# A change to a kernel

A Trainium2 kernel in raw Bass. Each change is traced through the code before it is run; then its result is given, and at the end why.

## The inputs

From the reference program:

~~~python
D_MODEL = 1024
BATCH = 1
SEQ = 256
DEPTH = 1
MEM_LEN = 256
D_MIX = D_MODEL
SSD_DIM = D_MIX // 2
SSD_HEAD_DIM = 64
SSD_HEADS = SSD_DIM // SSD_HEAD_DIM
SSD_GROUPS = 2
SSD_STATE = 64
CONV_K = 4
CHUNK = 128
SB_DIM = D_MIX - SSD_DIM
SB_HEAD_DIM = 64
SB_HEADS = SB_DIM // SB_HEAD_DIM
Q_BLOCK = 128
XA_HEADS = 4
XA_HEAD_DIM = 128
XA_DIM = XA_HEADS * XA_HEAD_DIM
D_FF = 4 * D_MODEL
EPS = 1e-5
GN = SSD_GROUPS * SSD_STATE
CONV_DIM = SSD_DIM + 2 * GN
IN_DIM = SSD_DIM + CONV_DIM + SSD_HEADS + 3 * SB_DIM
DEPTH_2 = 2
N_MIXERS = 2
N_CONV_LAYERS = (DEPTH_2 + N_MIXERS - 1) // N_MIXERS
N_NSA_LAYERS = DEPTH_2 // N_MIXERS
CONV_WIDTH = 31
N_HEADS = 16
HEAD_DIM = 64
N_KV = 4
GROUP = N_HEADS // N_KV
ROT_DIM = HEAD_DIM // 4
ROPE_THETA = 500000.0
CMP_LEN = 32
CMP_STRIDE = 16
CMP_HIDDEN = 256
SEL_LEN = 64
SEL_TOPK = 16
WINDOW = 512
D_FF_2 = 2816
FFN_CONV_WIDTH = 3
EPS_2 = 1e-6
PROJ_SIZES = (N_HEADS * HEAD_DIM,) + (N_KV * HEAD_DIM,) * 6 + (3 * N_HEADS,)
def setup_inputs(seed=0):
    out = dict(first_inputs(seed))
    for name, value in second_inputs(seed + 1).items():
        if name != "x":
            out[name + "_2"] = value
    return out
def setup_inputs(seed=0):
    import zlib
    import numpy as np
    out = dict(_drawn_inputs(seed))
    spreads = {}
    factors = {'conv_b': 3.416,
     'ssd_norm_g': 4.237,
     'sb_norm_g': 4.076,
     'norm_xa_g': 8.0,
     'norm_mem_g': 8.0,
     'norm_ff_g': 3.09,
     'conv_b_pw1_2': 3.88,
     'conv_ln_b_2': 4.075,
     'nsa_q_norm_2': 8.0,
     'nsa_kc_norm_2': 8.0,
     'nsa_ks_norm_2': 8.0,
     'nsa_kw_norm_2': 8.0,
     'nsa_pe_k_2': 8.0,
     'ffn_b_dw_2': 4.377}
    for name, (base, spread) in spreads.items():
        noise = np.random.default_rng([zlib.crc32(name.encode()), seed]).standard_normal(out[name].shape)
        drawn = base * np.exp(spread * noise) if base else spread * noise
        out[name] = __import__('jax').numpy.asarray(drawn.astype(out[name].dtype))
    for name, factor in factors.items():
        out[name] = (out[name] * factor).astype(out[name].dtype)
    return out
~~~

## The kernel

This version passes the check below. Parts that the changes do not touch are left out, as marked.

~~~python
from contextlib import ExitStack
import numpy as np
import concourse.bass as bass
from concourse import mybir
P = 128
T = 256
TT = T // P
D = 1024
KD = D // P
CH = 1024
RAW = 6
SPL = 4
AHEAD = 3
SSD_TILES, SSD_HEADS, SB_HEADS = 4, 8, 8
XA_HEADS = 4
# ... lines 16 to 22 stand in the diff
F32 = mybir.dt.float32
F32R = mybir.dt.float32r
ALU = mybir.AluOpType
ACT = mybir.ActivationFunctionType
AX = mybir.AxisListType.X
LAYERS = [("xbc", 6), ("q", 4), ("k", 4), ("z", 4), ("v", 4), ("mem_k", 4), ("mem_v", 4), ("w_out", 8),
          ("xq", 4), ("xo", 4), ("ff", 2 * FF_TILES), ("pw1", 16), ("pw2", 8), ("ffn0", 3 * UP_TILES),
          ("nsa_kc", 2), ("nsa_vc", 2), ("nsa_ks", 2), ("nsa_kw", 2), ("nsa_q", 2),
          ("ck_w1", 4), ("cv_w1", 4), ("nsa_q2", 6), ("nsa_v", 4), ("nsa_out", 8), ("ffn1", 3 * UP_TILES)]
START = {}
_n = 0
for _name, _count in LAYERS:
    START[_name] = _n
    _n += _count
# ... lines 37 to 43 stand in the diff
_n = 0
for _name, _count in VECTORS:
    VCOL[_name] = _n
    _n += _count
# ... lines 48 to 54 stand in the diff
    CCOL[_name] = _n
    _n += _count
N_CONST = _n
SMALLS = [("w_dt", 8 * 8), ("w_gate", 8 * 48), ("ck_w2", 2 * P), ("cv_w2", 2 * P)]
SCOL = {}
# ... lines 60 to 64 left out
NORMS = ["mix", "mem", "ssd", "sb", "xa", "ff", "final", "mix2_0", "ln", "ffn2_0", "mix2_1", "ffn2_1"]
# ... lines 66 to 73 left out
PREPS = ["mix", "xa", "ff", "mix2_0", "ffn2_0", "mix2_1", "ffn2_1"]
PREP = {n: i for i, n in enumerate(PREPS)}
GAIN = {"mix": "mix_g", "xa": "xa_g", "ff": "ff_g", "mix2_0": "mix2_g", "mix2_1": "mix2_g",
# ... lines 77 to 79 left out
SUMMED = ["xa", "ff", "ffn2_0", "ffn2_1"]
def program(nc, x_d, mem_d, stream_d, vec_d, const_d, small_d, out_d):
    stack = ExitStack()
    with stack:
# ... lines 84 to 86 left out
        def sem(name):
            if name not in sems:
                sems[name] = stack.enter_context(nc.semaphore(name))
            return sems[name]
# ... lines 91 to 98 left out
        VEC = sb("VEC", [P, N_VEC])
# ... lines 100 to 108 left out
        def group(specs):
            inner = ExitStack()
            got = {n: sb(n, s, dt, inner) for n, s, dt in specs}
            inner.close()
            return got
        A = group([("XP", [P, 6, T + 4], F32), ("CV", [P, 6, T], F32), ("XB", [P, 6, T], F32),
# ... lines 115 to 129 left out
        XC = MEM[:, 4:8, :].rearrange("p k t -> p (k t)").rearrange("p (a n) -> p a n", a=2)
        XCD = CV[:, 4:6, :].rearrange("p k t -> p (k t)")
        CBM, ACL, DS, DSX = (A[n] for n in ("CBM", "ACL", "DS", "DSX"))
        ST = SQ[:, 7]
        SBE = MEM[:, 0:4, :].rearrange("p k t -> p (k t)").rearrange("p (a n) -> p a n", a=2)
# ... lines 135 to 144 stand in the diff
        GU, UH, UL, TA, APD, CA, SA, VA = (C[n] for n in ("GU", "UH", "UL", "TA", "AP_", "CA", "SA", "VA"))
        E = group([("HS", [P, 6, 2, T], F32),
                   ("QN", [P, 8, T], F32), ("QP", [P, 8, T], F32), ("KN", [P, 2, T], F32), ("KR", [P, 4, T], F32),
                   ("KCV", [P, 4, T], F32), ("CBUF", [P, 2, 4, T], F32),
                   ("NV", [P, TT, 512], F32), ("GT", [P, TT, 48], F32), ("RSN", [P, TT], F32),
# ... lines 150 to 156 left out
        big = stack.enter_context(nc.psum_tensor("big", [P, 4, 512], F32))
# ... lines 158 to 164 left out
        dve_chain, act_chain, pool_chain = sem("dve_chain"), sem("act_chain"), sem("pool_chain")
        def vec(name, i=0):
            return VEC[:, VCOL[name] + i:VCOL[name] + i + 1]
        def gain(name, k):
            return vec(GAIN[name], 8 * int(name[-1]) + k if name[-2] == "_" else k)
        def x_count(name, k):
            return 8 * (PREP[name] - 1) + k + 1
        def con(name, a=0, b=None):
            w = dict(CONSTS)[name]
            return CON[:, CCOL[name] + a:CCOL[name] + (w if b is None else b)]
# ... lines 175 to 179 left out
        for name, count in [("xbc", 6), ("q", 4), ("k", 4), ("z", 4), ("v", 2), ("mem_k", 4), ("mem_v", 2),
                            ("w_out", 8), ("xq", 4), ("xo", 8), ("ff", FF_TILES), ("pw1", 16), ("pw2", 8),
# ... lines 182 to 185 left out
        def ff_up(j):
            return START["ff"] + (0 if j == 0 else 2 * j - 1)
        def ff_down(j):
            return START["ff"] + (2 * j + 2 if j < FF_TILES - 1 else 2 * FF_TILES - 1)
        class Chain:
            def __init__(self, eng, sem_):
                self.eng, self.sem, self.base, self.k, self.turn, self.per = eng, sem_, 0, 0, None, 0
            def add(self, ins):
                self.k += 1
                ins.then_inc(self.sem, 1)
                return self.value()
# ... lines 197 to 199 left out
            def link(self, ins):
                self.eng.wait_ge(self.sem, self.add(ins))
# ... lines 202 to 210 left out
        class Splitter:
# ... lines 212 to 217 left out
            def in_loop(self, turn, per_turn, cs):
                self.one(turn, per_turn, cs)
# ... lines 220 to 223 left out
        XSTAT = DSX[:, :].rearrange("p (s a t) -> p s a t", s=3, a=2)
# ... lines 225 to 267 left out
        def pe_nsa(pe, tile, token_part, three, rstd_columns, chunk_ready, acc_ready):
            def head_sums(n):
# ... lines 270 to 273 left out
                pe.matmul(mis[:, 0, 0:w], con("block_ones"), SH[:, n % 2, 0:w], start=True, stop=True,
                          skip_group_check=True).then_inc(sem("hn_ps"), 1)
            def rotate(n):
# ... lines 277 to 280 left out
                pe.matmul(mis[:, 1, 0:T], con("rope"), x, start=True, stop=True,
# ... lines 282 to 309 left out
            def turn_hidden():
                pe.wait_ge(sem("h1t_done"), 2)
                for i in range(4):
                    ins = pe.transpose(big[:, 0, P * i:P * i + 60], H1T[0:60, i // 2, P * (i % 2):P * (i % 2) + P],
                                       con("ident")[0:60, 0:60])
# ... lines 315 to 358 left out
            def scores(i):
# ... lines 360 to 363 left out
                for q, o, n in ((slice(P, T), 0, T), (slice(0, P), T, P)):
                    for e in range(2):
                        h = slice(64 * e, 64 * e + 64)
# ... lines 367 to 372 left out
            def turn(i):
# ... lines 374 to 376 left out
                for e in range(2):
                    for b in range(3):
                        c = (b + 1) % 3
                        ins = pe.transpose(mis[:, e, c * P:c * P + P], PP(i)[:, e, b * P:b * P + P], con("ident"))
                ins.then_inc(sem("at_t"), 1)
            def outputs(i):
                j, br = i // 2, i % 2
                o = acc[:, j % 2, 0:T]
                if br == 0:
                    q = slice(32 * (j % 4), 32 * (j % 4) + 32)
# ... lines 387 to 399 left out
            def turn_compressed():
                pe.wait_ge(acc_free, TILE["nsa_out"])
                pe.wait_ge(sem("pc_done"), 1)
                for s_ in range(2):
                    for tt in range(TT):
                        ins = pe.transpose(acc[:, 1, s_ * T + tt * P:s_ * T + tt * P + P],
                                           PC.rearrange("p (t j) n -> p t (j n)", t=2)[:, tt, s_ * P:s_ * P + P],
                                           con("ident"))
# ... lines 408 to 417 left out
        def act_nsa(act, ch, sp, rstd):
# ... lines 419 to 444 left out
            def z_high(kv):
                act.wait_ge(sem("zf_done"), kv + 1)
                act.activation(ZH[:, kv], ZF[:, kv], ACT.Copy).then_inc(sem("zh_done"), 1)
# ... lines 448 to 478 left out
            for i in range(STEPS + 5):
                if i < STEPS:
# ... lines 481 to 483 left out
                    for e in range(2):
                        for tt, (a, b) in ((1, (0, T)), (0, (T, P + T))):
                            ins = act.activation(PP(i)[:, e, a:b], big[:, 2 * (i % 2) + e, a:b], ACT.Exp,
                                                 bias=RM3[:, i % 3, e, 2 - 2 * tt:3 - 2 * tt],
# ... lines 488 to 491 left out
                if i == 2:
                    act.wait_ge(sem("pct_ps"), 1)
                    act.activation(PCT.rearrange("p s t -> p (s t)"), acc[:, 1, :], ACT.Copy).then_inc(sem("pct_done"), 1)
                if i >= 6 and i % 2 == 0:
                    j = (i - 6) // 2
                    act.wait_ge(sem("at_o"), 2 * j + 2)
                    act.activation(YH[:, j], acc[:, j % 2, 0:T], ACT.Copy).then_inc(yh_ready, 1)
        def dve_nsa(dve, ch, sp, used, scaled, rstd_done):
# ... lines 500 to 502 left out
            dve.tensor_copy(NCR[:, :, :], con("neg_causal").unsqueeze(1).broadcast_to([P, 2, P])).then_inc(
# ... lines 504 to 514 left out
            def rotated(n):
# ... lines 516 to 519 left out
                link(dve.tensor_tensor(T1[:, n % 2], x, con("cos"), ALU.mult))
                dve.wait_ge(sem("rope_ps"), n + 1)
                dve.tensor_tensor(T2[:, n % 2], mis[:, 1, 0:T], con("sin"), ALU.mult).then_inc(sem("hrot_read"), 1)
                if n < 4:
                    dve.wait_ge(sem("hrot_read"), n + 1)
                    dve.tensor_tensor(KR[:, n], T1[:, n % 2], T2[:, n % 2], ALU.add).then_inc(sem("kr_done"), 1)
            def positions(kv):
# ... lines 527 to 533 left out
                dve.wait_ge(dve_chain, last)
# ... lines 535 to 545 left out
            def hidden_turned():
# ... lines 547 to 556 left out
                dve.wait_ge(dve_chain, last)
                dve.sem_inc(sem("hrep_done"), 1)
            def compressed():
# ... lines 560 to 562 left out
                dve.tensor_tensor(VB[:, :, :], big[:, 1, 0:T].rearrange("p (s d) -> p s d", s=2),
                                  con("v_mask").unsqueeze(1).broadcast_to([P, 2, P]), ALU.mult).then_inc(sem("vb_done"), 1)
# ... lines 565 to 649 left out
        def pool_nsa(pool):
# ... lines 651 to 655 left out
            for n in range(4, NORMED):
                pool.wait_ge(sem("hrot_read"), n + 1)
                pool.tensor_tensor(QP[:, n - 4], T1[:, n % 2], T2[:, n % 2], ALU.add).then_inc(sem("hp_done"), 1)
            for i in range(STEPS):
# ... lines 660 to 665 left out
                for c, n, tt in ((0, 2, 1), (2, 1, 0)):
                    pool.tensor_tensor(g[:, :, c:c + n], inverse[:, :, tt:tt + 1].broadcast_to([P, 2, n]),
                                       gate[:, :, tt:tt + 1].broadcast_to([P, 2, n]), ALU.mult).then_inc(sem("at_rg"), 1)
# ... lines 669 to 674 left out
        def _(sp):
            sp.dma_start(VEC[:], vec_d).then_inc(sem("vec_loaded"), 16)
# ... lines 677 to 702 left out
        def _(pe):
# ... lines 704 to 726 left out
            def rstd_columns(out, name):
                pe.wait_ge(rstd_ready, NORM[name] + 1)
                for tt in range(TT):
                    ins = pe.matmul(out[:, tt:tt + 1], RS[:, tt * P:tt * P + P], con("ident", 0, 1), start=True, stop=True,
                                    skip_group_check=True)
                ins.then_inc(sem("rst_ps"), 1)
            def tile(c, t, hi, lo, base=None, slot=None, bank=None, first=False, norm=None):
# ... lines 734 to 736 left out
                if not first:
# ... lines 738 to 746 left out
            def token_part(c0, t0, hi, lo, i, halves=range(2)):
                if i == 0 and 0 in halves:
# ... lines 749 to 751 left out
                if 0 in halves:
                    chunk_ready(c)
                for k in halves:
# ... lines 755 to 762 left out
                if 1 in halves:
# ... lines 764 to 775 left out
            for j in range(6):
                c = START["xbc"] + j
                tile(c, j, XH, XL, base=xl0 if j == 0 else None, first=j < 2, norm="mix" if j == 0 else None)
# ... lines 779 to 797 left out
            for c in range(TT):
                for j in range(4):
                    ins = pe.transpose(big[:, c, j * P:j * P + P], XB[:, j, c * P:c * P + P], con("ident"))
                ins.then_inc(sem("xs_ps"), 1)
            for c in range(TT):
                for g in range(2):
                    h = slice(64 * g, 64 * g + 64)
# ... lines 805 to 807 left out
            pe.transpose(big[:, 3, 256:384], XB[:, 4, 0:P], con("ident")).then_inc(sem("bt_ps"), 1)
# ... lines 809 to 811 left out
            for c in range(TT):
                pe.matmul(mis[:, 1, 32 + 8 * c:40 + 8 * c], con("tri"), AN[:, c, :], start=True, stop=True,
# ... lines 814 to 818 left out
            for c in range(TT):
                for h in range(8):
                    ins = pe.matmul(big[:, 2 * c + h // 4, (h % 4) * P:(h % 4 + 1) * P], ABC[:, c, h, :], con("tri"),
# ... lines 822 to 840 left out
            def within(c, h):
                p = h // 2
                half = slice(64 * (h % 2), 64 * (h % 2) + 64)
# ... lines 844 to 846 left out
            def carried(h):
                p, gs = h // 2, slice(64 * (h // 4), 64 * (h // 4) + 64)
                half = slice(64 * (h % 2), 64 * (h % 2) + 64)
# ... lines 850 to 863 left out
            def later(h):
                pe.wait_ge(sem("sb_sp"), h + 1)
                z, s = big[:, h % 2, :], SBP[:, h % 2, :]
                pe.matmul(z[:, 0:T], con("neg_upto"), s[:, 0:T], start=False, stop=True, skip_group_check=True)
                pe.matmul(z[:, P:T], con("neg_ones"), s[:, T:T + P], start=False, stop=True, skip_group_check=True)
                pe.matmul(z[:, T:T + P], con("neg_upto"), s[:, T:T + P], start=False, stop=True,
                          skip_group_check=True).then_inc(sem("sb_c"), 1)
            def outputs(h):
                half, p = slice(64 * (h % 2), 64 * (h % 2) + 64), h // 2
# ... lines 873 to 879 left out
            for i in range(SB_HEADS + 2):
# ... lines 881 to 884 left out
                if i < SB_HEADS - 2:
                    token_part(START["mem_v"], TILE["mem_v"], YH, YL, i // 2 + 1, halves=[i % 2])
# ... lines 887 to 903 left out
            def xa_turn(h):
# ... lines 905 to 907 left out
                for m in range(2):
                    for tt in range(TT):
                        ins = pe.transpose(big[:, 2, m * T + tt * P:m * T + tt * P + P],
                                           SEG_P(h)[:, tt, m * P:m * P + P], con("ident"))
# ... lines 912 to 942 left out
            def wide(c, slot, us, first, last):
                chunk_ready(c)
                for m in range(KD):
                    o = big[:, m // 2, (m % 2) * T:(m % 2) * T + T]
                    ins = three(o, slot, m * P, UH[:, us], UL[:, us], first and m % 2 == 0, last)
# ... lines 948 to 951 left out
            C0, T0 = START["ff"], TILE["ff"]
            tile(C0, T0, XH, XL, base=(xl_ready, 8 * PREP["ff"]))
            summed_squares("ff")
# ... lines 955 to 971 left out
            sum_squares("final")
            acc_ready(TILE["pw1"])
            idle_passes(TILE["pw1"], 11)
            def gated(j):
# ... lines 976 to 996 stand in the diff
                return pe.matmul(mis[:, 1, 0:T], ONES[:, :], CX[:, j], start=j == 0, stop=j == KD - 1,
# ... lines 998 to 1011 stand in the diff
            acc_ready(TILE["pw2"])
            idle_passes(TILE["pw2"], 18)
            for j in range(KD):
                tile(START["pw2"] + j, TILE["pw2"] + j, YH, YL, base=(yl_ready, Y_BASE["pw2"]) if j == 0 else None)
            def ffn(i):
# ... lines 1017 to 1021 left out
                def step(c, tl, uc, cs, ts, us, first):
                    tile(c, tl, XH, XL, slot=cs % SPL, bank=ts % 2)
                    tile(c + 1, tl + 1, XH, XL, slot=(cs + 1) % SPL, bank=(ts + 1) % 2)
                    pe.wait_ge(u_low, uc)
                    wide(c + 2, (cs + 2) % SPL, us % 2, first, False)
                for t, js in turns_of_up(pe):
                    cs, ts, us = C0 + 3 * js - 1, T0 + 2 * js, base_u + js
                    step(plus(t, 12, cs), plus(t, 8, ts), plus(t, 4, us), cs, ts, js - 1, js == 1)
# ... lines 1030 to 1039 left out
        def _(act):
            ch = Chain(act, act_chain)
            link = ch.link
            def high(turn, per, cs):
                act.wait_ge(raw_loaded[cs % RAW], plus(turn, 16 * per // RAW, 16 * (cs // RAW + 1)))
                if cs >= SPL:
                    act.wait_ge(w_used, plus(turn, per, cs - SPL + 1))
                act.activation(WH[:, cs % SPL], WR[:, cs % RAW], ACT.Copy).then_inc(w_high, 1)
            sp = Splitter(high)
            def prep_one(name, k):
# ... lines 1050 to 1053 left out
                act.activation(XH[:, k], X[:, k], ACT.Copy, scale=gain(name, k)).then_inc(xh_ready, 1)
# ... lines 1055 to 1058 left out
            def rstd(name, out):
                act.wait_ge(nps_ready, NORM[name] + 1)
                e = EPS[:, int(NORM[name] > NORM["final"]):int(NORM[name] > NORM["final"]) + 1]
                link(act.activation(LNV[:, :], mis[:, 0, 0:T], ACT.Ln, bias=e, scale=1.0 / NORM_DIM.get(name, D)))
                act.activation(out[:, :], LNV[:, :], ACT.Exp, scale=-0.5).then_inc(rstd_ready, 1)
            def y_high(stage, k):
                act.wait_ge(gy_ready, GY_BASE[stage] + k + 1)
                act.activation(YH[:, k], GY[:, k], ACT.Copy).then_inc(yh_ready, 1)
# ... lines 1067 to 1073 left out
            link(act.activation(EAL[:, :], VEC[:, VCOL["a_log"]:VCOL["a_log"] + 8], ACT.Exp))
# ... lines 1075 to 1094 left out
            act.activation(DTE[:, :, :], DTE[:, :, :], ACT.Ln, bias=1.0).then_inc(sem("dte_done"), 1)
# ... lines 1096 to 1105 left out
            def sb_soft(h):
# ... lines 1107 to 1110 left out
                act.activation(e, e, ACT.Ln, bias=1.0).then_inc(sem("sb_ln"), 1)
# ... lines 1112 to 1140 left out
            def xa_exp(h):
                act.wait_ge(sem("xa_nm"), h + 1)
                for tt in range(TT):
                    ch.add(act.activation(SEG_P(h)[:, tt, :], big[:, h % 2, tt * T:tt * T + T], ACT.Exp,
                                          bias=XSTAT[:, 0, h % 2, tt:tt + 1], accum_out=XSTAT[:, 1, h % 2, tt:tt + 1]))
                act.wait_ge(act_chain, ch.value())
                act.sem_inc(sem("xa_p"), 1)
            for i in range(XA_HEADS + 3):
# ... lines 1149 to 1152 left out
                if 2 <= i <= XA_HEADS + 1:
                    h = i - 2
                    act.wait_ge(sem("xa_t"), h + 1)
                    act.activation(XPT(h).rearrange("p m t -> p (m t)"), big[:, 2, :],
                                   ACT.Copy).then_inc(sem("xa_pt"), 1)
                if i >= 3:
                    h = i - 3
                    act.wait_ge(sem("xa_o"), h + 1)
                    act.activation(YH[:, h], XO(h), ACT.Copy).then_inc(yh_ready, 1)
            for i in range(4):
                sp.to(START["xo"] + i + 1 + AHEAD)
                prep_one("ff", 2 * i)
                prep_one("ff", 2 * i + 1)
            gu_ready, u_high = sem("gu_ready"), sem("u_high")
            def u_split(turn, per, us):
                act.wait_ge(gu_ready, plus(turn, per, us + 1))
                act.activation(UH[:, us % 2], GU[:, us % 2], ACT.Copy).then_inc(u_high, 1)
            C0 = START["ff"]
            sp.to(C0 + 1 + AHEAD)
            rstd("ff", RS)
# ... lines 1173 to 1185 left out
                sp.to(C0 + 2 * j + 1 + AHEAD)
            sp.to(START["pw1"] + AHEAD)
            for k in range(KD):
                if k % 2 == 0:
                    act.wait_ge(sem("x_res"), k // 2 + 1)
# ... lines 1191 to 1200 stand in the diff
            for j in range(8):
                sp.to(C0 + 2 * j + 1 + AHEAD)
                act.wait_ge(acc_free, TILE["pw1"] + 2 * j + 1)
# ... lines 1204 to 1212 stand in the diff
                act.activation(SQ[:, k], CX[:, k], ACT.Square).then_inc(sq_ready, 1)
            rstd("ln", RS2)
            for k in range(KD):
                act.wait_ge(gy_ready, GY_BASE["pw2"] + k + 1)
                silu = ch.add(act.activation(GY[:, k], GY[:, k], ACT.Silu, bias=vec("ln_b", k), scale=vec("ln_g", k)))
                if k >= 1:
                    act.wait_ge(act_chain, silu - 1)
                    act.activation(YH[:, k - 1], GY[:, k - 1], ACT.Copy).then_inc(yh_ready, 1)
            act.wait_ge(act_chain, silu)
            act.activation(YH[:, KD - 1], GY[:, KD - 1], ACT.Copy).then_inc(yh_ready, 1)
# ... lines 1223 to 1225 left out
            def ffn(i):
# ... lines 1227 to 1237 left out
                for t, js in turns_of_up(act):
                    cs = C0 + 3 * js - 1
                    if isinstance(t, int):
                        sp.to(cs + 2 + AHEAD)
                        silu(0, js)
                        u_split(0, 0, base_u + js)
                        sp.to(cs + 3 + AHEAD)
                    else:
                        sp.in_loop(t, 12, cs + 3)
                        sp.in_loop(t, 12, cs + 4)
                        silu(t, js)
                        u_split(t, 4, base_u + js)
                        sp.in_loop(t, 12, cs + 5)
# ... lines 1251 to 1255 left out
            act_nsa(act, ch, sp, rstd)
# ... lines 1257 to 1261 left out
        def _(dve):
            ch = Chain(dve, dve_chain)
            link = ch.link
            def low(turn, per, cs):
                dve.wait_ge(w_high, plus(turn, per, cs + 1))
                dve.tensor_tensor(WL[:, cs % SPL], WR[:, cs % RAW], WH[:, cs % SPL].bitcast(F32),
# ... lines 1268 to 1281 left out
            def add_square(name, k, before=[0]):
# ... lines 1283 to 1285 left out
                if k > 1:
                    dve.wait_ge(dve_chain, before[0])
                ins = dve.tensor_tensor(SSUM[:, :], SQ[:, 0] if k == 1 else SSUM[:, :], SQ[:, k], ALU.add)
                if k < KD - 1:
                    before[0] = ch.add(ins)
                else:
                    ins.then_inc(sem("ssum_ready"), 1)
            def residual(ts, k, name):
                dve.tensor_tensor(X[:, k], acc[:, ts % 2, 0:T], X[:, k], ALU.add).then_inc(x_ready, 1)
# ... lines 1295 to 1311 left out
            def conv_in(j):
                x = lambda i: XP[:, j, i:i + T]
                w = lambda i: vec("conv_w", 4 * j + i)
                link(dve.tensor_scalar(CV[:, j], x(0), w(0), vec("conv_b", j), ALU.mult, ALU.add))
                for i in range(1, 4):
                    ins = dve.scalar_tensor_tensor(CV[:, j], x(i), w(i), CV[:, j], ALU.mult, ALU.add)
# ... lines 1318 to 1333 left out
            for j in range(4):
                sp.to(START["k"] + j + 1 + AHEAD)
                used(START["k"] + j)
                for e in range(2):
                    h = slice(64 * e, 64 * e + 64)
                    ins = dve.tensor_tensor(KT[h, e, j], acc[h, (TILE["k"] + j) % 2, 0:T], RS[h, :], ALU.mult)
                ins.then_inc(acc_free, 1)
                for k in (2 * j, 2 * j + 1):
                    dve.scalar_tensor_tensor(GY[:, k], MEM[:, k], vec("mem_g", k), RS2[:, :], ALU.mult,
# ... lines 1343 to 1356 left out
            for tt in range(TT):
                ins = dve.scalar_tensor_tensor(DTR[:, tt], mis[:, 1, tt * 8:tt * 8 + 8], RST[:, tt:tt + 1],
                                               VEC[:, VCOL["dt_bias"]:VCOL["dt_bias"] + 8], ALU.mult, ALU.add)
# ... lines 1360 to 1364 left out
            link(dve.scalar_tensor_tensor(DT[:, :, :], DTR[:, :, :], 0.0, DTE[:, :, :], ALU.max, ALU.add))
            link(dve.scalar_tensor_tensor(AN[:, :, :], DT[:, :, :], -1.0,
                                          EAL[:, :].unsqueeze(1).broadcast_to([P, TT, 8]), ALU.mult, ALU.mult))
            dve.sem_inc(sem("an_done"), 1)
            dve.tensor_copy(ABC.rearrange("p c h l -> p (c h) l"),
                            AN.rearrange("p c h -> p (c h)").unsqueeze(2).broadcast_to([P, 16, P])).then_inc(
# ... lines 1371 to 1376 left out
            for c in range(TT):
                dve.wait_ge(sem("xs_ps"), c + 1)
                link(dve.tensor_tensor(XC[:, c].rearrange("p (h d) -> p h d", h=8),
                                       big[:, c, :].rearrange("p (h d) -> p h d", h=8),
                                       DT[:, c, :].unsqueeze(2).broadcast_to([P, 8, 64]), ALU.mult))
# ... lines 1382 to 1384 left out
            dve.tensor_tensor(CBM.rearrange("p (c g) s -> p g c s", c=2),
                              big[:, 2:4, 0:T].rearrange("p g (c s) -> p g c s", c=2),
                              con("tri").unsqueeze(1).unsqueeze(1).broadcast_to([P, 2, 2, P]),
# ... lines 1388 to 1394 left out
            dve.tensor_tensor(XCD[:, :].rearrange("p (h d) -> p h d", h=8), XC[:, 0].rearrange("p (h d) -> p h d", h=8),
                              DS[:, :].unsqueeze(2).broadcast_to([P, 8, 64]), ALU.mult).then_inc(sem("xcd_done"), 1)
# ... lines 1397 to 1403 left out
            for c in range(TT):
                mem_key(2 + c)
                dve.wait_ge(sem("seg_exp"), c + 1)
                dve.tensor_tensor(MM[c].rearrange("p (g e) l -> p g e l", g=2),
                                  SEG[c].rearrange("p (g e) l -> p g e l", g=2),
                                  CBM[:, 2 * c:2 * c + 2, :].unsqueeze(2).broadcast_to([P, 2, 4, P]),
                                  ALU.mult).then_inc(sem("mm_done"), 1)
            for g in range(2):
                gs = slice(64 * g, 64 * g + 64)
                link(dve.tensor_tensor(CE[gs, :, :], XB[gs, 5, P:T].unsqueeze(1).broadcast_to([64, 4, P]),
# ... lines 1414 to 1418 left out
            strict = con("strict").unsqueeze(1).broadcast_to([P, 2, P])
            def softplus(h):
                dve.wait_ge(sem("sb_ln"), h + 1)
                s = SBP[:, h % 2, :]
                link(dve.scalar_tensor_tensor(s[:, 0:384], big[:, h % 2, 0:384], 0.0, SBE[:, h % 2, 0:384],
                                              ALU.max, ALU.add))
# ... lines 1425 to 1428 left out
            for p in range(4):
                link(dve.scalar_tensor_tensor(XP[:, p, 0:T], XB[:, p], vec("d_skip", p),
                                              big[:, 2 + p // 2, (p % 2) * T:(p % 2) * T + T], ALU.mult, ALU.add))
# ... lines 1432 to 1447 left out
            for i in range(SB_HEADS + 1):
# ... lines 1449 to 1461 left out
                if i == 5:
                    rstd_done("ssd")
                    for k in range(4):
                        dve.scalar_tensor_tensor(GY[:, k], YS(k), vec("ssd_g", k), RS2[:, :], ALU.mult,
# ... lines 1466 to 1468 left out
            for k in range(4):
                dve.scalar_tensor_tensor(GY[:, 4 + k], OS[:, k], vec("sb_g", k), RS2[:, :], ALU.mult,
# ... lines 1471 to 1476 left out
            for i in range(XA_HEADS + 3):
                if 2 <= i <= XA_HEADS + 1:
# ... lines 1479 to 1481 left out
                    dve.tensor_tensor(SEG_P(h), SEG_P(h), XSTAT[:, 2, h % 2, :].unsqueeze(2).broadcast_to([P, TT, T]),
# ... lines 1483 to 1500 left out
            for i in range(4):
                dve.wait_ge(sem("xo_half"), i + 1)
                residual(TILE["xo"] + 2 * i, 2 * i, "ff")
                sp.to(START["xo"] + i + 1 + AHEAD)
                used(START["xo"] + i)
                residual(TILE["xo"] + 2 * i + 1, 2 * i + 1, "ff")
                after_residual(2 * i, "ff")
                after_residual(2 * i + 1, "ff")
            gu_ready, u_low = sem("gu_ready"), sem("u_low")
            def hidden(turn, per, js):
                ts = TILE["ff"] + js
# ... lines 1512 to 1516 left out
            C0 = START["ff"]
            sp.to(C0 + 1 + AHEAD)
            rstd_done("ff")
# ... lines 1520 to 1536 left out
            sp.to(START["pw1"] + AHEAD)
            def add_wide(c, layer, ready, count=1, norm=None):
                for b in range(4):
# ... lines 1540 to 1544 left out
                    dve.tensor_tensor(x, big[:, b, :], x, ALU.add).then_inc(ready, count)
# ... lines 1546 to 1552 left out
            rstd_done("final")
            for k in range(KD):
                dve.scalar_tensor_tensor(X[:, k], X[:, k], vec("final_g", k), RS2[:, :], ALU.mult,
                                         ALU.mult).then_inc(x_ready, 1)
                if k > 0:
# ... lines 1558 to 1563 stand in the diff
                used(START["pw1"] + 2 * j)
                scaled(SG[:, j % 2], TILE["pw1"] + 2 * j, wait=False)
                sp.to(START["pw1"] + 2 * j + 1 + AHEAD)
            def value_half(j):
                sp.to(START["pw1"] + 2 * j + 2 + AHEAD)
                used(START["pw1"] + 2 * j + 1)
                scaled(AT[:, j % 2], TILE["pw1"] + 2 * j + 1, wait=False)
# ... lines 1571 to 1618 stand in the diff
                dve.tensor_tensor(CX[:, k], CX[:, k], MU[:, :], ALU.subtract).then_inc(sem("cx_centred"), 1)
            rstd_done("ln")
            for k in range(KD):
                dve.tensor_tensor(GY[:, k], CX[:, k], RS2[:, :], ALU.mult).then_inc(gy_ready, 1)
            for j in range(KD):
                used(START["pw2"] + j)
                t = TILE["pw2"] + j
                dve.scalar_tensor_tensor(X[:, j], acc[:, t % 2, 0:T], vec("b_pw2", j), X[:, j], ALU.add,
                                         ALU.add).then_inc(x_ready, 1)
                after_residual(j, "ffn2_0")
                sp.to(START["pw2"] + j + 1 + AHEAD)
            def ffn(i):
                C0, T0 = START[f"ffn{i}"], TILE[f"ffn{i}"]
                base_u, base_s = FF_TILES + i * UP_TILES, i * UP_TILES
                def step(turn, js, ca):
                    def w(q):
                        col = VCOL["fconv"] + 4 * (i * UP_TILES + js) + q
                        return VEC[:, col:col + 1] if isinstance(turn, int) else VEC[:, bass.ds(turn * 16 + col, 1)]
# ... lines 1637 to 1644 left out
                    ch.link(dve.tensor_scalar(CA[:, s], APD[:, s, 0:T], w(0), w(3), ALU.mult, ALU.add))
                    ch.link(dve.scalar_tensor_tensor(CA[:, s], APD[:, s, 1:1 + T], w(1), CA[:, s], ALU.mult, ALU.add))
                    dve.scalar_tensor_tensor(CA[:, s], APD[:, s, 2:2 + T], w(2), CA[:, s], ALU.mult,
                                             ALU.add).then_inc(sem("fconv_done"), 1)
# ... lines 1649 to 1664 left out
                for t, js in turns_of_up(dve, ch, 8):
# ... lines 1666 to 1675 left out
            dve_nsa(dve, ch, sp, used, scaled, rstd_done)
            for j in range(KD):
                used(START["nsa_out"] + j)
                residual(TILE["nsa_out"] + j, j, "ffn2_1")
                after_residual(j, "ffn2_1")
                sp.to(START["nsa_out"] + j + 1 + AHEAD)
            dve.memset(APD[:, :, 0:2], 0.0)
            ffn(1)
# ... lines 1684 to 1692 stand in the diff
                    pool.tensor_scalar(G[:, k], X[:, k], gain(name, k), None, ALU.mult).then_inc(sem("g_ready"), 1)
            def y_low(stage, k):
                pool.wait_ge(yh_ready, Y_BASE[stage] + k + 1)
                pool.tensor_tensor(YL[:, k], GY[:, k], YH[:, k].bitcast(F32), ALU.subtract).then_inc(yl_ready, 1)
            def u_low_part(turn, per, us):
# ... lines 1698 to 1708 left out
            for j in range(FF_TILES):
                u_low_part(0, 0, j)
                if 18 <= j < 26:
                    diagonals(j - 18)
# ... lines 1713 to 1723 left out
def _features(v, n):
    return np.ascontiguousarray(v).reshape(n, P).T
def _outer(w, tiles):
    k = w.shape[0] // P
    return w.reshape(k, P, tiles, P).transpose(2, 1, 0, 3).reshape(tiles, P, k * P)
def _token(w):
    return w.reshape(4, 2, P, 512).transpose(0, 2, 1, 3).reshape(4, P, CH)
def _rows(w):
    return w.reshape(-1, P, CH)
def _constants():
    i = np.arange(P)
    f = np.float32
    rope = np.zeros((P, P), f)
# ... lines 1737 to 1741 left out
    inv = (500000.0 ** (-np.arange(half, dtype=f) * (2.0 / 16))).astype(f)
    ang = (np.arange(T, dtype=f)[:, None] * inv[None, :]).astype(f)
    cos, sin = np.ones((P, T), f), np.zeros((P, T), f)
    for b in (0, 64):
        for d in range(16):
            cos[b + d], sin[b + d] = np.cos(ang[:, d % 8]), np.sin(ang[:, d % 8])
    end = np.arange(16) * 16 + 31
    t = np.arange(T).reshape(TT, P).T
    ok = (end[None, None, :] <= t[:, :, None]) & (np.arange(16) < N_CMP)[None, None, :]
    parts = {
        "ident": np.eye(P), "neg_ones": -np.ones((P, P)),
        "neg_upto": -(i[:, None] >= i[None, :]).astype(f), "tri": (i[:, None] <= i[None, :]),
        "strict": (i[:, None] < i[None, :]), "block_ones": (i[:, None] // 64 == i[None, :] // 64),
# ... lines 1755 to 1761 stand in the diff
    import concourse.bacc as bacc
    from concourse.bass_utils import run_bass_kernel_spmd
    a = {k: np.asarray(v) for k, v in inputs.items()}
    w_in = a["w_in"][0]
    z, xbc, dt, q, k, v = np.split(w_in, [512, 1280, 1288, 1800, 2312], axis=1)
# ... lines 1767 to 1773 stand in the diff
        up, down = _outer(w1, FF_TILES), _rows(w2)
        steps = [up[0:1]]
        for j in range(1, FF_TILES):
            steps += [up[j:j + 1], down[j - 1:j]]
        return np.concatenate(steps + [down[FF_TILES - 1:]])
    def ffn(w_up, w_down):
        up, down = _outer(w_up, 2 * UP_TILES), _rows(w_down)
# ... lines 1781 to 1783 left out
        return np.concatenate(steps + [down[UP_TILES - 1:]])
    def cmp_w1(w):
        return w.reshape(4, 4, P, 256).transpose(0, 2, 1, 3).reshape(4, P, CH)
    values = np.stack([nsa[4].reshape(D, 4, 64), nsa[6].reshape(D, 4, 64)], axis=2).reshape(D, 512)
    queries = _outer(nsa[0][:, heads], 8)
# ... lines 1789 to 1795 stand in the diff
              _outer(a["nsa_w_out_2"][0][heads], 8), ffn(a["ffn_w_up_2"][1], a["ffn_w_down_2"][1])]
# ... lines 1797 to 1802 stand in the diff
    fconv = np.concatenate([np.concatenate([a["ffn_w_dw_2"][i], a["ffn_b_dw_2"][i][None]]) for i in range(2)])
    fconv = np.concatenate([taps(fconv[4 * i:4 * i + 4], UP_TILES) for i in range(2)], axis=1)
    columns = {
        "mix_g": _features(a["norm_mix_g"][0], 8), "conv_w": taps(a["conv_w"][0], 6), "conv_b": _features(a["conv_b"][0], 6),
        "d_skip": _features(np.repeat(a["d_skip"][0], 64), 4), "ssd_g": _features(a["ssd_norm_g"][0], 4),
        "sb_g": _features(a["sb_norm_g"][0], 4), "xa_g": _features(a["norm_xa_g"][0], 8),
        "mem_g": _features(a["norm_mem_g"][0], 8), "ff_g": _features(a["norm_ff_g"][0], 8),
# ... lines 1810 to 1817 stand in the diff
        "dt_bias": np.tile(a["dt_bias"], (P, 1)), "a_log": np.tile(a["a_log"], (P, 1)),
    }
    vectors = np.concatenate([columns[n] for n, _ in VECTORS], axis=1)
    def by_tile(w):
        k = w.shape[0] // P
        return w.reshape(k, P, -1).transpose(1, 0, 2).reshape(P, -1)
    gate_cols = np.concatenate([nsa[7][:, 3 * h:3 * h + 3] for h in order], axis=1)
    smalls = np.concatenate([by_tile(dt), by_tile(gate_cols), by_tile(np.tile(a["nsa_ck_w2_2"][0], (1, 2))),
                             by_tile(np.tile(a["nsa_cv_w2_2"][0], (1, 2)))], axis=1)
    def feature_major(x):
        return x[0].T.reshape(KD, P, T).transpose(1, 0, 2)
    arrays = {"x_t": feature_major(a["x"]), "mem_t": feature_major(a["mem"]), "weights": stream, "vectors": vectors,
              "constants": _constants(), "small_weights": smalls}
    arrays = {n: np.ascontiguousarray(x) for n, x in arrays.items()}
# ... lines 1832 to 1837 left out
    return np.ascontiguousarray(got.transpose(1, 0, 2).reshape(D, T).T).reshape(1, T, D)
~~~

## The check

Each version is built for the chip and then run in the instruction-level simulator with its race detector on. The run must end, and the outputs must be finite and agree with the reference within bounds. A version can fail by a data race, a semaphore race, a deadlock, NaN or inf, wrong values, a read of memory that it has not written, or a refusal by the build. The simulator fills memory that was never written with NaN and refuses most reads of bytes that still belong to an earlier tile.

## Change 1, to the kernel above

~~~diff
--- before.py
+++ after.py
@@ -16,7 +16,9 @@
 FF_TILES = 4096 // P
 UP_TILES = 2816 // P
 CONV_W = 31
-PE_TAPS = 18
+QUADS = (CONV_W + 3) // 4
+STACKED = T + 4 * (QUADS - 1)
+UPS = 4
 N_CMP = (T - 32) // 16 + 1
 EPS1, EPS2 = 1e-5, 1e-6
 MASKED = -float(2 ** 100)
@@ -37,7 +39,7 @@
 N_CHUNKS = _n
 VECTORS = [("mix_g", 8), ("conv_w", 24), ("conv_b", 6), ("d_skip", 4), ("ssd_g", 4), ("sb_g", 4), ("xa_g", 8),
            ("mem_g", 8), ("ff_g", 8), ("final_g", 8), ("mix2_g", 16), ("ffn2_g", 16), ("b_pw1", 16),
-           ("w_dw", 8 * CONV_W), ("b_dw", 8), ("ln_g", 8), ("ln_b", 8), ("b_pw2", 8),
+           ("w_dw", 8 * 4 * QUADS), ("b_dw", 8), ("ln_g", 8), ("ln_b", 8), ("b_pw2", 8),
            ("q_g", 1), ("kc_g", 1), ("ks_g", 1), ("kw_g", 1), ("fconv", 2 * UP_TILES * 4),
            ("pe_k", 16), ("pe_v", 16), ("dt_bias", 8), ("a_log", 8)]
 VCOL = {}
@@ -48,7 +50,7 @@
 N_VEC = _n
 CONSTS = [("ident", 128), ("neg_ones", 128), ("neg_upto", 128), ("tri", 128), ("strict", 128),
           ("block_ones", 128), ("rope", 128), ("neg_causal", 128), ("cmp_neg", 32), ("cmp_01", 32),
-          ("v_mask", 128), ("ident2", 64), ("cos", T), ("sin", T)]
+          ("v_mask", 128), ("ident4", 32), ("cos", T), ("sin", T)]
 CCOL = {}
 _n = 0
 for _name, _count in CONSTS:
@@ -135,10 +137,10 @@
         SBP = MEM[:, 4:8, :].rearrange("p k t -> p (k t)").rearrange("p (a n) -> p a n", a=2)
         SBW = CV[:, 0:4, :].rearrange("p k t -> p (k t)").rearrange("p (a n) -> p a n", a=2)
         OS = QT
-        B = group([("SG", [P, 2, T], F32), ("AT", [P, 2, T], F32), ("UP", [P, KD, T + CONV_W - 1], F32),
-                   ("CX", [P, KD, T], F32), ("CD", [P, 2, 2, 2, T], F32), ("MU", [P, T], F32),
-                   ("DG", [P, 4, PE_TAPS, 2, 64], F32)])
-        SG, AT, UPAD, CX, CD, MU, DG = (B[n] for n in ("SG", "AT", "UP", "CX", "CD", "MU", "DG"))
+        B = group([("SG", [P, 2, T], F32), ("AT", [P, 2, T], F32), ("UP", [P, UPS, STACKED + 4], F32),
+                   ("CX", [P, KD, T], F32), ("MU", [P, T], F32), ("STK", [P, UPS, 4, STACKED], F32),
+                   ("DG", [P, KD, 4 * QUADS, 32], F32)])
+        SG, AT, UPAD, CX, MU, STK, DG = (B[n] for n in ("SG", "AT", "UP", "CX", "MU", "STK", "DG"))
         C = group([("GU", [P, 2, T], F32), ("UH", [P, 2, T], F32R), ("UL", [P, 2, T], F32R),
                    ("TA", [P, 2, T], F32), ("AP_", [P, 2, T + 2], F32), ("CA", [P, 2, T], F32),
                    ("SA", [P, 2, T], F32), ("VA", [P, 2, T], F32)])
@@ -976,21 +978,16 @@
                 for i in (2 * j, 2 * j + 1):
                     tile(START["pw1"] + i, TILE["pw1"] + i, XH, XL, base=(xl_ready, 8 * PREP["mix2_0"]) if i == 0 else None,
                          norm="mix2_0" if i == 0 else None)
-            def taps(p):
-                pe.wait_ge(sem("up_ready"), 2 * p + 2)
-                pe.wait_ge(sem("diagonals"), 2 * p + 2)
-                if p >= 2:
-                    pe.wait_ge(sem("cx_whole"), 2 * p - 2)
-                halves = [(r, c, slice(64 * r, 64 * r + 64), slice(64 * c, 64 * c + 64)) for r in range(2) for c in range(2)]
-                for i in range(PE_TAPS):
-                    for r, c, rs, cs in halves:
-                        pe.matmul(big[cs, 2 * (p % 2) + r, 0:T], DG[rs, p, i, c, :], UPAD[rs, 2 * p + c, i:i + T],
-                                  start=i == 0, stop=False, skip_group_check=True)
-                pe.wait_ge(sem("part_done"), 4 * p + 4)
-                for a in range(2):
-                    for r, c, rs, cs in halves:
-                        ins = pe.matmul(big[cs, 2 * (p % 2) + r, 0:T], con("ident2")[rs], CD[rs, p % 2, c, a],
-                                        start=False, stop=a == 1, skip_group_check=True)
+            def taps(j):
+                pe.wait_ge(sem(f"stacked{j % UPS}"), 64 * (j // UPS + 1))
+                pe.wait_ge(sem("diagonals"), j + 1)
+                if j >= 4:
+                    pe.wait_ge(sem("cx_whole"), j - 3)
+                for m in range(QUADS):
+                    for g in range(4):
+                        ins = pe.matmul(big[32 * g:32 * g + 32, j % 4, 0:T], DG[:, j, g * QUADS + m, :],
+                                        STK[:, j % UPS, g, 4 * m:4 * m + T], start=m == 0, stop=m == QUADS - 1,
+                                        skip_group_check=True)
                 ins.then_inc(sem("taps_ps"), 1)
             def sum_features(j):
                 pe.wait_ge(sem("cx_whole"), j + 1)
@@ -998,14 +995,12 @@
                                  skip_group_check=True)
             gated(0)
             gated(1)
-            for p in range(4):
-                if p < 3:
-                    gated(2 * p + 2)
-                    gated(2 * p + 3)
-                taps(p)
-                if p >= 1:
-                    sum_features(2 * p - 2)
-                    sum_features(2 * p - 1)
+            for j in range(KD):
+                if j + 2 < KD:
+                    gated(j + 2)
+                taps(j)
+                if j >= 2:
+                    sum_features(j - 2)
             sum_features(KD - 2)
             sum_features(KD - 1).then_inc(sem("mean_ps"), 1)
             sum_squares("ln")
@@ -1191,10 +1186,17 @@
                 act.activation(SQ[:, k], X[:, k], ACT.Square).then_inc(sq_ready, 1)
             rstd("final", RS2)
             prep("mix2_0")
-            def conv_out(p):
-                act.wait_ge(sem("taps_ps"), p + 1)
-                for r in range(2):
-                    act.activation(CX[:, 2 * p + r], big[:, 2 * (p % 2) + r, 0:T], ACT.Copy).then_inc(sem("cx_whole"), 1)
+            def conv_out(j):
+                act.wait_ge(sem("taps_ps"), j + 1)
+                act.activation(CX[:, j], big[:, j % 4, 0:T], ACT.Identity, bias=vec("b_dw", j)).then_inc(sem("cx_whole"), 1)
+            def stack_shifts(j):
+                act.wait_ge(sem("up_ready"), j + 1)
+                if j >= UPS:
+                    act.wait_ge(sem("taps_ps"), j - UPS + 1)
+                for g in range(4):
+                    x = UPAD[32 * g:32 * g + 32, j % UPS, 0:STACKED]
+                    shifts = bass.AP(x.tensor, x.offset, [list(x.ap[0]), [1, 4], [1, STACKED]])
+                    act.dma_start(STK[:, j % UPS, g, :], shifts).then_inc(sem(f"stacked{j % UPS}"), 16)
             C0 = START["pw1"]
             sp.to(C0 + 1 + AHEAD)
             rstd("mix2_0", RS)
@@ -1204,9 +1206,11 @@
                 act.activation(SG[:, j % 2], SG[:, j % 2], ACT.Sigmoid,
                                bias=vec("b_pw1", 2 * j)).then_inc(sem("gate_done"), 1)
                 sp.to(C0 + 2 * j + 2 + AHEAD)
-                if j % 2 == 1 and j >= 3:
-                    conv_out((j - 3) // 2)
-            conv_out(3)
+                stack_shifts(j)
+                if j >= 3:
+                    conv_out(j - 3)
+            for j in range(KD - 3, KD):
+                conv_out(j)
             act.preload_act_table_set("natural_log_exp_and_others")
             for k in range(KD):
                 act.wait_ge(sem("cx_centred"), k + 1)
@@ -1558,6 +1562,7 @@
                     x_low("mix2_0", k - 1)
             x_low("mix2_0", KD - 1)
             dve.memset(UPAD[:, :, 0:CONV_W - 1], 0.0)
+            dve.memset(UPAD[:, :, CONV_W - 1 + T:], 0.0)
             sp.to(START["pw1"] + 1 + AHEAD)
             rstd_done("mix2_0")
             def gate_half(j):
@@ -1571,48 +1576,14 @@
             def gated(j):
                 dve.wait_ge(acc_free, TILE["pw1"] + 2 * j + 2)
                 dve.wait_ge(sem("gate_done"), j + 1)
-                dve.scalar_tensor_tensor(UPAD[:, j, CONV_W - 1:], AT[:, j % 2], vec("b_pw1", 2 * j + 1), SG[:, j % 2],
+                if j >= UPS:
+                    dve.wait_ge(sem(f"stacked{j % UPS}"), 64 * (j // UPS))
+                dve.scalar_tensor_tensor(UPAD[:, j % UPS, CONV_W - 1:CONV_W - 1 + T], AT[:, j % 2], vec("b_pw1", 2 * j + 1), SG[:, j % 2],
                                          ALU.add, ALU.mult).then_inc(sem("up_ready"), 1)
-            own = CONV_W - PE_TAPS
-            tapped = [0, 0]
-            def taps(p, first, stop):
-                for m in range(first, stop):
-                    c, n = m // own, m % own
-                    j, i = 2 * p + c, PE_TAPS + m % own
-                    x, w, o = UPAD[:, j, i:i + T], vec("w_dw", CONV_W * j + i), CD[:, p % 2, c, n % 2]
-                    if n == 0:
-                        dve.wait_ge(sem("up_ready"), j + 1)
-                        if p >= 2:
-                            dve.wait_ge(sem("taps_ps"), p - 1)
-                        tapped[0] = ch.add(dve.tensor_scalar(o, x, w, vec("b_dw", j), ALU.mult, ALU.add))
-                    elif n == 1:
-                        tapped[1] = ch.add(dve.tensor_scalar(o, x, w, None, ALU.mult))
-                    else:
-                        dve.wait_ge(dve_chain, tapped[n % 2])
-                        ins = dve.scalar_tensor_tensor(o, x, w, o, ALU.mult, ALU.add)
-                        if n < own - 2:
-                            tapped[n % 2] = ch.add(ins)
-                        else:
-                            ins.then_inc(sem("part_done"), 1)
-            for p in range(5):
-                if p < 4:
-                    gate_half(2 * p)
-                if p >= 1:
-                    taps(p - 1, 0, 3)
-                if p < 4:
-                    value_half(2 * p)
-                    gated(2 * p)
-                if p >= 1:
-                    taps(p - 1, 3, 6)
-                if p < 4:
-                    gate_half(2 * p + 1)
-                if p >= 1:
-                    taps(p - 1, 6, 9)
-                if p < 4:
-                    value_half(2 * p + 1)
-                    gated(2 * p + 1)
-                if p >= 1:
-                    taps(p - 1, 9, 2 * own)
+            for j in range(8):
+                gate_half(j)
+                value_half(j)
+                gated(j)
             dve.wait_ge(sem("mean_ps"), 1)
             link(dve.tensor_scalar(MU[:, :], mis[:, 1, 0:T], 1.0 / D, None, ALU.mult))
             for k in range(KD):
@@ -1684,9 +1655,9 @@
         @block.gpsimd
         def _(pool):
             def diagonals(j):
-                w = VEC[:, VCOL["w_dw"] + CONV_W * j:VCOL["w_dw"] + CONV_W * j + PE_TAPS]
-                pool.tensor_tensor(DG[:, j // 2, :, j % 2, :], con("ident2").unsqueeze(1).broadcast_to([P, PE_TAPS, 64]),
-                                   w.unsqueeze(2).broadcast_to([P, PE_TAPS, 64]), ALU.mult).then_inc(sem("diagonals"), 1)
+                w = VEC[:, VCOL["w_dw"] + 4 * QUADS * j:VCOL["w_dw"] + 4 * QUADS * (j + 1)]
+                pool.tensor_tensor(DG[:, j], con("ident4").unsqueeze(1).broadcast_to([P, 4 * QUADS, 32]),
+                                   w.unsqueeze(2).broadcast_to([P, 4 * QUADS, 32]), ALU.mult).then_inc(sem("diagonals"), 1)
             def scaled_x(name):
                 pool.wait_ge(xl_ready, 8 * PREP[name] + 8)
                 for k in range(KD):
@@ -1755,7 +1726,7 @@
         "rope": rope, "neg_causal": np.where(i[None, :] <= i[:, None], 0.0, MASKED),
         "cmp_neg": np.where(ok, 0.0, MASKED).reshape(P, 32), "cmp_01": ok.reshape(P, 32),
         "v_mask": ((i[:, None] % 32) // 16 == i[None, :] // 64) & (i[:, None] % 16 < N_CMP),
-        "ident2": np.concatenate([np.eye(64), np.eye(64)]), "cos": cos, "sin": sin,
+        "ident4": np.repeat(np.eye(32), 4, axis=0), "cos": cos, "sin": sin,
     }
     return np.concatenate([np.asarray(parts[n], f) for n, _ in CONSTS], axis=1)
 def kernel(**inputs):
@@ -1767,7 +1738,6 @@
     nsa = np.split(a["nsa_w_in_2"][0], list(np.cumsum([1024] + [256] * 6)), axis=1)
     order = [h for s in range(2) for i in range(4) for h in (8 * s + i, 8 * s + 4 + i)]
     heads = np.concatenate([np.arange(64 * h, 64 * h + 64) for h in order])
-    conv_out = np.array([P * (2 * p + c) + 64 * r + i for p in range(4) for r in range(2) for c in range(2) for i in range(64)])
     pw1 = a["conv_w_pw1_2"][0]
     gate_then_a = np.concatenate([np.arange(P) + c for j in range(8) for c in (1024 + P * j, P * j)])
     def ff(w1, w2):
@@ -1789,7 +1759,7 @@
     stream = [_outer(xbc, 6), _outer(q, 4), _outer(k, 4), _outer(z, 4), _token(v), _outer(a["w_xk"][0], 4),
               _token(a["w_xv"][0]), _outer(a["w_out"][0], 8), _outer(a["w_xq"][0], 4),
               _outer(a["w_xo"][0], 8).reshape(4, 2, P, 512).transpose(0, 2, 1, 3).reshape(4, P, CH),
-              ff(a["w_ff1"][0], a["w_ff2"][0]), _outer(pw1[:, gate_then_a], 16), _outer(a["conv_w_pw2_2"][0][conv_out], 8),
+              ff(a["w_ff1"][0], a["w_ff2"][0]), _outer(pw1[:, gate_then_a], 16), _outer(a["conv_w_pw2_2"][0], 8),
               ffn(a["ffn_w_up_2"][0], a["ffn_w_down_2"][0]),
               _outer(nsa[1], 2), _outer(nsa[2], 2), _outer(nsa[3], 2), _outer(nsa[5], 2), queries[:2],
               cmp_w1(a["nsa_ck_w1_2"][0]), cmp_w1(a["nsa_cv_w1_2"][0]), queries[2:], _token(values),
@@ -1797,6 +1767,9 @@
     stream = np.concatenate(stream)
     def taps(w, tiles):
         return w.reshape(w.shape[0], tiles, P).transpose(2, 1, 0).reshape(P, -1)
+    def stacked(w):
+        w = np.concatenate([w, np.zeros((4 * QUADS - CONV_W, D), w.dtype)]).reshape(QUADS, 4, 8, 4, 32)
+        return w.transpose(4, 1, 2, 3, 0).reshape(P, -1)
     def pairs(pe):
         return pe.reshape(16, P).T
     twice = lambda g: np.tile(g.reshape(64, 1), (2, 1))
@@ -1810,8 +1783,8 @@
         "final_g": _features(a["final_g"], 8), "mix2_g": _features(a["mix_norm_g_2"].reshape(-1), 16),
         "ffn2_g": _features(a["ffn_norm_g_2"].reshape(-1), 16),
         "b_pw1": _features(a["conv_b_pw1_2"][0][gate_then_a], 16),
-        "w_dw": taps(a["conv_w_dw_2"][0], 8), "b_dw": _features(a["conv_b_dw_2"][0], 8),
-        "ln_g": _features(a["conv_ln_g_2"][0][conv_out], 8), "ln_b": _features(a["conv_ln_b_2"][0][conv_out], 8),
+        "w_dw": stacked(a["conv_w_dw_2"][0]), "b_dw": _features(a["conv_b_dw_2"][0], 8),
+        "ln_g": _features(a["conv_ln_g_2"][0], 8), "ln_b": _features(a["conv_ln_b_2"][0], 8),
         "b_pw2": _features(a["conv_b_pw2_2"][0], 8), "q_g": twice(a["nsa_q_norm_2"][0]), "kc_g": twice(a["nsa_kc_norm_2"][0]),
         "ks_g": twice(a["nsa_ks_norm_2"][0]), "kw_g": twice(a["nsa_kw_norm_2"][0]), "fconv": fconv,
         "pe_k": pairs(a["nsa_pe_k_2"][0]), "pe_v": pairs(a["nsa_pe_v_2"][0]),
~~~

### Trace

1. Hunks in order.
- Constants: `PE_TAPS` goes; `QUADS` = 34 // 4 = 8, `STACKED` = 256 + 28 = 284, `UPS` = 4.
- `VECTORS`: `w_dw` 8·31 to 8·32 columns. `CONSTS`: `ident2` (64) becomes `ident4` (32).
- Group B: `UP` becomes [P, 4, 288], `CD` goes, `STK` [P, 4, 4, 284] arrives, `DG` becomes [P, 8, 32, 32].
- PE: `taps(j)` per tile, banks `big[:, j % 4]`, waits on `stacked{j % UPS}`, `diagonals`, `cx_whole`; new loop order.
- ACT: `conv_out(j)` with `Identity` and a bias; `stack_shifts(j)` issues four DMAs.
- DVE: second memset of `UPAD`; `gated` uses slot j % 4 and waits; vector taps and `part_done` go.
- Pool: `diagonals` fills `DG[:, j]`.
- Host: `ident4`, `stacked(w)`, the `conv_out` permutation dropped in three places.

2. Index algebra of the stack. The source is `[list(x.ap[0]), [1, 4], [1, STACKED]]` with 32 partitions, so its order is (channel c, shift s, t). The destination `STK[:, j % UPS, g, :]` is 128 partitions by 284, so row 4c+s holds UPAD[32g+c, t+s]. `np.repeat(np.eye(32), 4, axis=0)` gives row 4c+s a one in column c. `stacked` reshapes to (m, s, j, g, c) and transposes to (c, s, j, g, m): row 4c+s, column 32j+8g+m, tap 4m+s. The kernel takes `DG[:, j, g * QUADS + m, :]` against `STK[..., 4 * m:4 * m + T]`, giving sum w[4m+s]·UPAD[t+4m+s]. The 32nd tap is zero from `np.zeros((4 * QUADS - CONV_W, D), ...)`. This agrees with the convolution.

3. Is every byte read also written? `UPAD` has columns 0..287. Columns 0..29 and 286..287 are memset, and 30..285 come from `gated`. The DMA reads up to 3+283 = 286. `STK` columns read reach 28+255 = 283, the last written. The source pattern stays in its own row and slot, so the skill's DMA warning about running past the row does not apply. Its dimension 0 alone steps partitions on both sides, as the DMA page asks. A repeated source is allowed there; the destination names each element once.

4. Is the DMA accepted? Shapes are [32, 4, 284] and [128, 284], both 36352 elements, both F32, issued from ACT with no cast. 32 and 128 both divide by 16, so 16 engines work. Each run is 1136 bytes, and descriptor counts are far below 65,535. Whether the builder insists on equal shapes is not in the printed lines; the Trainium skill does not say. This remains a residual risk.

5. Slot and semaphore counts. j=0: `gated(0)` sets `up_ready` to 1, ACT issues four DMAs, `stacked0` reaches 64, and PE `taps(0)` waits 64·1. Four DMAs share one semaphore, but the wait is for the whole sum, so intermediate counts cannot satisfy it. j=4: DVE waits `stacked0` ≥ 64, so the reads of slot 0 have ended before `gated(4)` overwrites it. ACT waits `up_ready` ≥ 5 and `taps_ps` ≥ 1, so `STK` slot 0 has been consumed; `stacked0` then goes to 128 and PE waits 64·2. Could the j=4 increments meet the j=0 wait? No: they are issued only after `taps_ps` ≥ 1. j=7: DVE waits 64 on `stacked3`, ACT waits `taps_ps` ≥ 4, PE waits 128. Every reuse is ordered.

6. Does the memset reach the DMA in order? Both memsets are on VectorE, whose queue the skill calls strict FIFO. Before `gated(0)` there are waits on `acc_free` and `gate_done`, whose producers follow later VectorE work. `up_ready` is raised by an instruction after the memsets, and it does not read their columns.

7. PSUM. `taps(j)` writes quadrant g of bank j % 4, with M=32 and K=128. PSUM starts 0/32/64/96 are legal column tiles. Does the `start` of g=1 erase g=0? The PSUM page gives a zero region of bank × quadrants written, and each g has its own quadrant, so it does not. Each of the eight m steps has `start=m == 0`. For j=4 PE waits `cx_whole` ≥ 1, that is `conv_out(0)` having read bank 0; for j=7 it waits ≥ 4. ACT therefore reads a different bank from the one PE writes. `sum_features` stays in `mis[:, 1]`, accumulated from j=0 to 7 with no other printed group on that bank in between.

8. Deadlock. First trip: PE does `gated(0)`, `gated(1)`, `gated(2)`, `taps(0)`. ACT does the sigmoid, its weight splits, then blocks in `stack_shifts(0)` on `gated(0)`. DVE's `value_half(0)` needs the split that ACT issued before blocking, by `sp.to(C0 + 2 * j + 2 + AHEAD)`. Middle trip j=5: ACT awaits `up_ready` 6, which needs PE `gated(5)`, issued at loop index 3 after `taps(2)` and `sum_features(0)`. Those need the stack of ACT trip 2 and `conv_out(0)` of ACT trip 3, both earlier. ACT then wants `taps_ps` ≥ 2, and `conv_out(2)` wants 3; both are already met.

9. Last trips: `gated(7)` is at PE index 5, after `taps(4)` and `sum_features(2)`, which need `conv_out(0)` and `conv_out(2)` from ACT trips 3 and 5. ACT trip 7 then issues stack 7 and `conv_out(4)`, and the tail does 5, 6 and 7. PE index 6 needs `cx_whole` ≥ 5 for `sum_features(4)`; index 7 needs 6 for `sum_features(5)`. All are supplied without ACT awaiting a later PE item: `conv_out(5)` needs only `taps(5)`, and `conv_out(7)` only `taps(7)`. No cycle closes.

10. DVE without the tap work. `SG[:, j % 2]` is rewritten by `gate_half(j)` after `gated(j-2)`: ACT awaits its `up_ready` in `stack_shifts(j-2)` before the sigmoid whose `gate_done` DVE awaits in `gated(j-1)`. `gated` still waits `acc_free` for its `AT` input and `gate_done` for `SG`. `part_done` has no waiter left among printed lines, and the chain counts are generated by `ch.add`, so removing adds shifts both sides together.

11. Memory. Old B: 2048+2048+9152+8192+8192+1024+36864 = 67520 bytes. New B: 2048+2048+4608+8192+1024+18176+32768 = 68864 bytes, growth 1344; `VEC` adds 32 and `CON` loses 128. The whole total cannot be formed. `group` closes its stack, so B and C appear to share a base. `DG` is filled during the ff loop, while C (16400 bytes) is live. In listed order `DG` starts at 36096, beyond C. `STK` starts at 17920, also beyond C. `CX` at 8704 overlaps C, but it is written after ff has drained into `X`, and ffn follows the reads of `CX`.

12. Remaining operands. `DG[:, j]`, the `ident4` broadcast and the weight broadcast are all [128, 32, 32] in SBUF, legal for GpSimd. `diagonals` increments run j = 0..7 in order and PE waits j+1. `ACT.Identity` takes a [P, 1] SBUF bias and a PSUM input; the ScalarE page puts identity in every table set. `b_dw`, `ln_g`, `ln_b` and the `pw2` rows now use natural channel order, matching output row 32g+c of tile j. Each output gets its bias once.

13. Weighing. No ordering, bank, layout or coverage fault follows from the printed lines. The riskiest new access is the DMA from `UPAD` into `STK`. Its reuse is closed by `dve.wait_ge(sem(f"stacked{j % UPS}"), 64 * (j // UPS))` and `act.wait_ge(sem("taps_ps"), j - UPS + 1)`. What stays open is the builder's view of unequal DMA shapes, and the unseen space total. The forecast is a pass.

Verdict before the run: it passes the check (chance of passing: 80 in 100).

### Result

The version passed the check. It also gave the right result on a Trainium2 chip.

## Why change 1 passed

A near version failed with a semaphore race:

~~~text
SemaphoreRace: PE (I-2587) waits for semaphore $169 stacked >= 64, which can be met by Activation (I-7026) (incremented it to 16), Activation (I-7027) (incremented it to 32), Activation (I-7028) (incremented it to 48), Activation (I-7029) (incremented it to 64) and also by Activation (I-7027) (incremented it to 32), Activation (I-7028) (incremented it to 48), Activation (I-7029) (incremented it to 64), Activation (I-7039) (incremented it to 80): on hardware the wait may pass after either.
~~~

From that version to this one:

~~~diff
--- before.py
+++ after.py
@@ -980,5 +980,5 @@
                          norm="mix2_0" if i == 0 else None)
             def taps(j):
-                pe.wait_ge(sem("stacked"), 64 * (j + 1))
+                pe.wait_ge(sem(f"stacked{j % UPS}"), 64 * (j // UPS + 1))
                 pe.wait_ge(sem("diagonals"), j + 1)
                 if j >= 4:
@@ -1197,5 +1197,5 @@
                     x = UPAD[32 * g:32 * g + 32, j % UPS, 0:STACKED]
                     shifts = bass.AP(x.tensor, x.offset, [list(x.ap[0]), [1, 4], [1, STACKED]])
-                    act.dma_start(STK[:, j % UPS, g, :], shifts).then_inc(sem("stacked"), 16)
+                    act.dma_start(STK[:, j % UPS, g, :], shifts).then_inc(sem(f"stacked{j % UPS}"), 16)
             C0 = START["pw1"]
             sp.to(C0 + 1 + AHEAD)
@@ -1578,5 +1578,5 @@
                 dve.wait_ge(sem("gate_done"), j + 1)
                 if j >= UPS:
-                    dve.wait_ge(sem("stacked"), 64 * (j - UPS + 1))
+                    dve.wait_ge(sem(f"stacked{j % UPS}"), 64 * (j // UPS))
                 dve.scalar_tensor_tensor(UPAD[:, j % UPS, CONV_W - 1:CONV_W - 1 + T], AT[:, j % 2], vec("b_pw1", 2 * j + 1), SG[:, j % 2],
                                          ALU.add, ALU.mult).then_inc(sem("up_ready"), 1)
~~~

The riskiest point is the completion count of the shift DMAs. ACT issues four per tile, and `stack_shifts(1)` and `stack_shifts(2)` do not wait for earlier stacks: only `if j >= UPS` adds a `taps_ps` wait, and PE issues `gated(1)` and `gated(2)` before `taps(0)`. Tile 3 is held back from tile 0, because PE issues `gated(3)` only after `taps(0)` and its wait. Up to three neighbouring tiles' DMAs can therefore be in flight together.

The near version counted them all on `sem("stacked")`. Its message says PE's wait for 64 can be met by I-7026 to I-7029, or by I-7027, I-7028, I-7029 and I-7039. I-7039 brings the count to 80, so it is the fifth DMA on the semaphore, tile 1's first, and `taps(0)` could read a `STK` part that I-7026 has not written.

The rule is on the DMA skill page, and the message agrees: one semaphore per in-flight slot, since a later DMA's increments can fill an earlier one's count.

Here `sem(f"stacked{j % UPS}")` gives each slot its own count. Four DMAs still share it, but `64 * (j // UPS + 1)` demands all four. Tile 4 returns to `stacked0` only after `act.wait_ge(sem("taps_ps"), j - UPS + 1)`, with value 1; `taps(0)` raises that after its own wait for 64 has passed. The DVE wait, `64 * (j // UPS)`, follows the same slots before `UPAD` is overwritten.

The trace in hindsight. Step 5 decided it: it traced tile 0, tile 4 and tile 7 through `stacked{j % UPS}` and closed reuse with `taps_ps`. It did not spell out that tiles 0 to 2 can overlap in flight, which is what the separate semaphores are for.

Step 6 leaned partly on left-out lines, since `scaled`, which helps to raise the waits before `gated(0)`, is not printed. Step 11 assumed that B and C share a base. The pass settles the doubts of steps 4 and 11: the build accepted the [32, 4, 284] to [128, 284] DMA, and the space sufficed. The chip run gave the right result.

To carry over. When a change adds DMAs for several buffer slots, check whether a later slot's DMAs can be issued both before an earlier slot's wait has passed and before that slot's own DMAs have completed. If they can, and the earlier slot's wait is for less than the whole sum of the DMAs in flight on the semaphore, hold the later slot's DMAs back until the earlier slot's wait has passed, or, as here, give each slot in flight its own semaphore, a wait for its full sum, and a wait that orders the slot's reuse.
